# A change to a kernel

A Trainium2 kernel in Tile for eight cores. Each change is traced through the code before it is run; then its result is given, and at the end why.

## The inputs

From the reference program:

~~~python
D_MODEL = 1024
BATCH = 1
SEQ = 512
DEPTH = 2
D_MIX = D_MODEL
CHUNK = 128
A_GROUPS = 4
A_WIDTH = D_MIX // 4
A_HEAD = A_WIDTH // A_GROUPS
B_GROUPS = 4
B_WIDTH = D_MIX // 4
CONV_W = 3
C_HEADS = 4
C_WIDTH = D_MIX // 2
C_HEAD = C_WIDTH // C_HEADS
ROPE_BASE = 10000.0
D_PROJ = 2 * A_WIDTH + 3 * B_WIDTH + 4 * C_WIDTH
D_FF = 2816
MACARON = 0.5
EPS = 1e-6
kernel_name = "hybrid_gmlp_shortconv_retention_macaron"
_drawn_inputs = setup_float32
def setup_float32(seed: int = 0) -> dict:
    key = jax.random.key(0)
    ks = jax.random.split(key, 18)
    f32 = jnp.float32
    def w(k, shape, fan_in):
        return jax.random.normal(k, shape, f32) * (fan_in ** -0.5)
    def gain(k, shape):
        return 1.0 + 0.1 * jax.random.normal(k, shape, f32)
    return {
        "x": jax.random.normal(ks[0], (BATCH, SEQ, D_MODEL), f32),
        "ffn1_norm": gain(ks[1], (DEPTH, D_MODEL)),
        "ffn1_w_gate": w(ks[2], (DEPTH, D_MODEL, D_FF), D_MODEL),
        "ffn1_w_up": w(ks[3], (DEPTH, D_MODEL, D_FF), D_MODEL),
        "ffn1_w_down": w(ks[4], (DEPTH, D_FF, D_MODEL), D_FF),
        "mix_norm": gain(ks[5], (DEPTH, D_MODEL)),
        "w_in": w(ks[6], (DEPTH, D_MODEL, D_PROJ), D_MODEL),
        "gmlp_v_norm": gain(ks[7], (DEPTH, A_WIDTH)),
        "gmlp_w_s": w(ks[8], (DEPTH, A_GROUPS, CHUNK, CHUNK), CHUNK),
        "gmlp_b_s": 1.0 + 0.1 * jax.random.normal(ks[9], (DEPTH, A_GROUPS, CHUNK), f32),
        "conv_w": w(ks[10], (DEPTH, CONV_W, B_WIDTH), CONV_W),
        "ret_gn": gain(ks[11], (DEPTH, C_WIDTH)),
        "w_out": w(ks[12], (DEPTH, D_MIX, D_MODEL), D_MIX),
        "ffn2_norm": gain(ks[13], (DEPTH, D_MODEL)),
        "ffn2_w_gate": w(ks[14], (DEPTH, D_MODEL, D_FF), D_MODEL),
        "ffn2_w_up": w(ks[15], (DEPTH, D_MODEL, D_FF), D_MODEL),
        "ffn2_w_down": w(ks[16], (DEPTH, D_FF, D_MODEL), D_FF),
        "final_norm": gain(ks[17], (D_MODEL,)),
    }
def setup_float32(seed=0):
    import zlib
    import numpy as np
    out = dict(_drawn_inputs(seed))
    spreads = {}
    factors = {}
    for name, (base, spread) in spreads.items():
        noise = np.random.default_rng([zlib.crc32(name.encode()), seed]).standard_normal(out[name].shape)
        drawn = base * np.exp(spread * noise) if base else spread * noise
        out[name] = __import__('jax').numpy.asarray(drawn.astype(out[name].dtype))
    for name, factor in factors.items():
        out[name] = (out[name] * factor).astype(out[name].dtype)
    return out
def setup_inputs():
    return {k: jnp.asarray(v).astype(jnp.bfloat16) for k, v in setup_float32(0).items()}
~~~

## The kernel

This version passes the check below. Lines that stand in the diff are not repeated here, as marked.

~~~python
import math
import ml_dtypes
import numpy as np
import concourse.bass as bass
from concourse import mybir
BF = mybir.dt.bfloat16
F32 = mybir.dt.float32
ALU = mybir.AluOpType
ACT = mybir.ActivationFunctionType
SYNC = mybir.DependencyInfo(mybir.DependencyClass.Sync, mybir.DependencyReason.DATA)
NCORE = 8
S, D, FF = 512, 1024, 2816
FL = FF // NCORE
DEPTH = 2
NCH = 4
KT = D // 128
EPS = 1e-6
MT = [(0, 128), (128, 128), (256, 96)]
PW = 640
ALL8 = ("core_a", "core_b", "hbm")
def input_shard_spec():
    spec = {}
    for f in ("ffn1", "ffn2"):
        spec[f + "_w_gate"] = (None, None, ALL8)
        spec[f + "_w_up"] = (None, None, ALL8)
        spec[f + "_w_down"] = (None, ALL8, None)
    spec["w_in"] = (None, ALL8, None)
    return spec
def _const_bf16():
    ident = np.eye(128, dtype=np.float64)
    a = np.arange(16)
    sel = (np.arange(128)[:, None] % 16 == a[None, :]).astype(np.float64)
    shifts = []
    for i in range(2):
        m = np.zeros((128, 128))
        for t in range(128):
            s = t - 2 + i
            if s >= 0:
                m[s, t] = 1.0
        shifts.append(m)
    halos = []
    for i in range(2):
        m = np.zeros((128, 128))
        for t in range(128):
            s = t - 2 + i
            if s < 0:
                m[128 + s, t] = 1.0
        halos.append(m)
    half = 64
    inv = np.power(np.float32(10000.0), -np.arange(half, dtype=np.float32) / np.float32(half))
    ang = (np.arange(S, dtype=np.float32)[:, None] * inv[None, :]).astype(np.float64)
    cos = np.cos(ang).reshape(NCH, 128, half).transpose(1, 0, 2).reshape(128, NCH * half)
    sin = np.sin(ang).reshape(NCH, 128, half).transpose(1, 0, 2).reshape(128, NCH * half)
    cols = [ident, sel, 0.5 * sel, *shifts, *halos, np.ones((128, 1)), np.zeros((128, 1)), cos, sin]
    return np.ascontiguousarray(np.concatenate(cols, axis=1).astype(ml_dtypes.bfloat16))
def _const_f32():
    ident16 = np.zeros((128, 16))
    ident16[:16] = np.eye(16)
    ones = np.ones((128, 128))
    neghalf = np.full((128, 1), -0.5)
    return np.ascontiguousarray(np.concatenate([ident16, ones, neghalf], axis=1).astype(np.float32))
def _const_core():
    out = np.zeros((NCORE, 128, 132), dtype=np.float64)
    t = np.arange(128)
    for c in range(NCORE):
        h = c // 2
        lg = math.log1p(-(2.0 ** (-5.0 - h)))
        scale = 128.0 ** -0.5
        mask = (t[None, :] >= t[:, None]).astype(np.float64)
        out[c, :, 0:128] = mask * (scale * np.exp(-lg * (t + 1.0)))[:, None]
        out[c, :, 128] = scale * np.exp(lg * (127.0 - t))
        out[c, :, 129] = EPS / np.exp(2.0 * lg * (t + 1.0))
        out[c, :, 130] = np.exp(lg * 128.0)
        out[c, :, 131] = 4.0 * EPS
    return np.ascontiguousarray(out.astype(np.float32))
def kernel(tc, ins, outs):
    nc = tc.nc
    G = [list(range(NCORE))]
    pid = nc.sync.partition_id()
    hd = nc.sync.snap(pid // 2)
    odd = nc.sync.snap(pid % 2)
    pid_v = nc.vector.partition_id()
    cb_np, cf_np, cc_np = _const_bf16(), _const_f32(), _const_core()
    cb_d = nc.inline_tensor(cb_np, name="const_bf")
    cf_d = nc.inline_tensor(cf_np, name="const_f32")
    cc_d = nc.inline_tensor(cc_np, name="const_core")
    import contextlib
    with contextlib.ExitStack() as es:
        cst = es.enter_context(tc.sbuf_pool(name="cst", bufs=1))
# ... lines 90 to 98 stand in the diff
        o = 0
        ident = cb[:, 0:128]
        sel1 = cb[:, 128:144]
        selh = cb[:, 144:160]
        shift = [cb[:, 160:288], cb[:, 288:416], ident]
        halo = [cb[:, 416:544], cb[:, 544:672]]
        ones_b = cb[:, 672:673]
        cosv = cb[:, 674:674 + 256].rearrange("p (n f) -> p n f", n=NCH)
        sinv = cb[:, 930:930 + 256].rearrange("p (n f) -> p n f", n=NCH)
        ident16 = cf[0:16, 0:16]
        ones16 = cf[0:16, 16:144]
        neghalf = cf[:, 144:145]
        decay = cc[:, 0:128]
        zeta = cc[:, 128:129]
        epsc = cc[:, 129:130]
        gamc = cc[:, 130:131]
        eps4 = cc[:, 131:132]
        xs = [cst.tile([128, D], BF, name=f"xs{n}") for n in range(NCH)]
        nc.sync.dma_start(out=xs[0][:], in_=ins["x"][0, 0:128, :])
        nc.sync.dma_start(out=cb[:], in_=cb_d[:])
        nc.sync.dma_start(out=cf[:], in_=cf_d[:])
        gB = cst.tile([128, D], BF, name="gB")
        nc.sync.dma_start(out=gB[:], in_=ins["ffn1_norm"][0:1, :].to_broadcast([128, D]))
        warm = cst.tile([128, 1], F32, name="warm")
        nc.scalar.activation(warm[0:16, :], cf[0:16, 144:145], ACT.Silu)
        W = {}
        def ffn_tiles(l, f):
            W[l, f] = (
                wts.tile([128, KT, FL], BF, name=f"wg{l}{f}"),
                wts.tile([128, KT, FL], BF, name=f"wu{l}{f}"),
                wts.tile([128, 3, D], BF, name=f"wd{l}{f}"),
            )
        def ffn_loads(l, f):
            wg, wu, wd = W[l, f]
            out = []
            for nm, t in (("gate", wg), ("up", wu)):
                src = ins[f"{f}_w_{nm}"][l].rearrange("(k p) f -> p k f", p=128)
                for k in range(0, KT, 4):
                    out.append((t[:, k:k + 4, :], src[:, k:k + 4, :]))
            for j, (m0, mw) in enumerate(MT):
                out.append((wd[0:mw, j, :], ins[f"{f}_w_down"][l, m0:m0 + mw, :]))
            return out
        for l in range(DEPTH):
            for f in ("ffn1", "ffn2"):
                ffn_tiles(l, f)
        def emit_load(pair, after=None):
            d = nc.sync.dma_start(out=pair[0], in_=pair[1])
            if after is not None:
# ... lines 147 to 162 stand in the diff
            ins["mix_norm"][1], ins["ffn2_norm"][1], None,
        ]
        g8 = cst.tile([8, 6, 128], BF, name="g8")
        for i, s_ in enumerate(gsrc):
            src = ins["final_norm"][:] if s_ is None else s_
            nc.sync.dma_start(out=g8[:, i, :], in_=src.rearrange("(k p) -> k p", p=128))
        nc.sync.dma_start(out=cc[:], in_=cc_d[bass.ds(pid, 1)].rearrange("o p f -> (o p) f"))
        wraw = [None] * DEPTH
        wst = [None] * DEPTH
        win = [wts.tile([128, KT, PW], BF, name=f"win{l}") for l in range(DEPTH)]
        wout = [wts.tile([128, D], BF, name=f"wout{l}") for l in range(DEPTH)]
        wsn = [cst.tile([128, 128], BF, name=f"wsn{l}") for l in range(DEPTH)]
        wsT = [cst.tile([128, 128], BF, name=f"wsT{l}") for l in range(DEPTH)]
        bsc = [cst.tile([128, 1], BF, name=f"bsc{l}") for l in range(DEPTH)]
        bsh = [cst.tile([128, 1], F32, name=f"bsh{l}") for l in range(DEPTH)]
        vgB = [cst.tile([128, 32], BF, name=f"vgB{l}") for l in range(DEPTH)]
        cwB = [cst.tile([128, 3, 32], BF, name=f"cwB{l}") for l in range(DEPTH)]
        gnB = [cst.tile([128, 64], BF, name=f"gnB{l}") for l in range(DEPTH)]
        def mix_small_loads(l, after=None):
            def ld(o_, i_):
                emit_load((o_, i_), after)
            ld(wout[l][0:32, :], ins["w_out"][l, bass.ds(pid * 32, 32), :])
            ld(wout[l][32:64, :], ins["w_out"][l, bass.ds(pid * 32 + 256, 32), :])
            ld(wout[l][64:128, :], ins["w_out"][l, bass.ds(pid * 64 + 512, 64), :])
            ld(wsn[l][:], ins["gmlp_w_s"][l, bass.ds(hd, 1)].rearrange("o t s -> (o t) s"))
            ld(bsc[l][:], ins["gmlp_b_s"][l, bass.ds(hd, 1)].rearrange("o (t u) -> (o t) u", u=1))
            ld(vgB[l][:], ins["gmlp_v_norm"][l:l + 1, bass.ds(pid * 32, 32)].to_broadcast([128, 32]))
            ld(gnB[l][:], ins["ret_gn"][l:l + 1, bass.ds(pid * 64, 64)].to_broadcast([128, 64]))
# ... lines 191 to 197 stand in the diff
            nc.gpsimd.affine_select(
                out=wsT[l][:], in_=tmp[:], pattern=[[1, 128]], compare_op=ALU.is_ge,
                fill=0.0, base=0, channel_multiplier=-1,
            )
            nc.vector.tensor_scalar(bsh[l][:], bsc[l][:], 0.5, None, ALU.mult)
        def mix_win_load(l, after=None):
            wraw[l] = wts.tile([128, 3328], BF, name="wraw")
# ... lines 205 to 215 stand in the diff
                for s_ in range(2):
                    cp(dst[:, :, s_, :], src)
            vsrc = r[:, 2304:2816].rearrange("p (h s f) -> p h s f", s=2, f=64)
            for s_ in range(2):
                dst = t[:, :, 256 + 64 * s_:320 + 64 * s_].rearrange("p (h s) f -> p h s f", s=2)
                cp(dst[:, :, 0, :], vsrc[:, :, s_, :])
                cp(dst[:, :, 1, :], vsrc[:, :, 1 - s_, :])
            cp(t[:, :, 384:448], r[:, 2816:3328].rearrange("p (c f) -> p c f", c=8))
            cp(t[:, :, 448:480], r[:, 0:256].rearrange("p (c f) -> p c f", c=8))
            asrc = r[:, 256:512].rearrange("p (h s f) -> p h s f", s=2, f=32)
            for s_ in range(2):
                dst = t[:, :, 480 + 32 * s_:512 + 32 * s_].rearrange("p (h s) f -> p h s f", s=2)
                cp(dst[:, :, 0, :], asrc[:, :, s_, :])
                cp(dst[:, :, 1, :], asrc[:, :, 1 - s_, :])
# ... lines 230 to 235 stand in the diff
        NBLK = 3 * DEPTH
        NS = 2 * NCH * NBLK + DEPTH
        coll = es.enter_context(
            tc.collective(
                replica_groups=G,
                shared_outs=[t[:] for t in recv + xTg + fin + win],
                sems=NS,
            )
        )
        sem_i = [0]
        def exchange(out_ap, in_ap, **kw):
            s_ = coll.sems[sem_i[0]]
# ... lines 248 to 329 stand in the diff
            nc.vector.tensor_tensor(t2[:], qk[:], sn.unsqueeze(1).to_broadcast([128, 4, 64]), ALU.mult)
            rot = act.tile([128, 2, 2, 64], BF, name="rot")
            t1v = t1[:].rearrange("p (q h) f -> p q h f", h=2)
# ... lines 333 to 387 stand in the diff
            nc.vector.scalar_tensor_tensor(z2[:], th[:], 1.0, ab[:, 0:96], ALU.add, ALU.mult)
            st2 = act.tile([128, 6], F32, name="st2")
            mv2 = act.tile([128, 2], F32, name="mv2")
            nc.vector.bn_stats(st2[:], z2[:, 32:96])
            nc.vector.bn_aggr(mv2[:], st2[:])
            ve2 = act.tile([128, 1], F32, name="ve2")
            nc.vector.tensor_scalar(ve2[:], mv2[:, 1:2], 4.0 * EPS, None, ALU.add)
            ra = act.tile([128, 1], F32, name="ra")
# ... lines 396 to 422 stand in the diff
                nc.tensor.matmul(pd[:], yT[:], wout[l][:, j * 512:(j + 1) * 512], start=True, stop=True)
                if j == 0:
# ... lines 425 to 435 stand in the diff
            xr = act.tile([128, 128], F32, name=f"xres{n}")
            nc.vector.tensor_tensor(xr[:], ps[:, 0:128], xres[n][:], ALU.add)
            xres[n] = xr
            sq = act.tile([128, 128], BF, name="sq")
            nc.scalar.activation(sq[:], xr[:], ACT.Square)
# ... lines 441 to 446 stand in the diff
            ms = act.tile([16, 1], F32, name="ms2")
# ... lines 448 to 512 stand in the diff
~~~

## The check

Each version is built for the chip and then run in the instruction-level simulator with its race detector on. The run must end, and the outputs must be finite and agree with the reference within bounds. A version can fail by a data race, a semaphore race, a deadlock, NaN or inf, wrong values, a read of memory that it has not written, or a refusal by the build. The simulator fills memory that was never written with NaN and refuses most reads of bytes that still belong to an earlier tile. Tile gives a tile its slot at its first write; tiles of one tag take their slots in the order in which the code first writes them, while other ready work may be reordered; a deadlock over slots is found when the kernel is built.

## Change 1, to the kernel above

~~~diff
--- before.py
+++ after.py
@@ -90,9 +90,13 @@
         wts = es.enter_context(tc.sbuf_pool(name="wts", bufs=1))
         xch = es.enter_context(tc.sbuf_pool(name="xch", bufs=1))
         act = es.enter_context(tc.sbuf_pool(name="act", bufs=2))
-        pmm = es.enter_context(tc.psum_pool(name="pmm", bufs=4))
+        pmm = es.enter_context(tc.psum_pool(name="pmm", bufs=3))
         pdn = es.enter_context(tc.psum_pool(name="pdn", bufs=2))
-        psm = es.enter_context(tc.psum_pool(name="psm", bufs=2))
+        pss = es.enter_context(tc.psum_pool(name="pss", bufs=1))
+        pmx = es.enter_context(tc.psum_pool(name="pmx", bufs=1))
+        ptp = es.enter_context(tc.psum_pool(name="ptp", bufs=1))
+        EN = mybir.EngineType
+        es.enter_context(tc.manual_schedule(engines={EN.PE, EN.Activation, EN.DVE, EN.Pool}))
         cb = cst.tile([128, cb_np.shape[1]], BF, name="cb")
         cf = cst.tile([128, cf_np.shape[1]], F32, name="cf")
         cc = cst.tile([128, 132], F32, name="cc")
@@ -147,16 +151,15 @@
                 tc.add_manual_dep(d.ins, after.ins.name, SYNC, reason="pace")
             return d
         first = ffn_loads(0, "ffn1")
-        for p_ in first[:2]:
+        def load_x(n):
+            nc.sync.dma_start(out=xs[n][:], in_=ins["x"][0, n * 128:(n + 1) * 128, :])
+        for p_ in first[:4]:
             emit_load(p_)
-        for n in range(1, 2):
-            nc.sync.dma_start(out=xs[n][:], in_=ins["x"][0, n * 128:(n + 1) * 128, :])
-        for p_ in first[2:4]:
+        load_x(1)
+        for p_ in first[4:]:
             emit_load(p_)
         for n in range(2, NCH):
-            nc.sync.dma_start(out=xs[n][:], in_=ins["x"][0, n * 128:(n + 1) * 128, :])
-        for p_ in first[4:]:
-            emit_load(p_)
+            load_x(n)
         gT = cst.tile([128, 6, KT], BF, name="gT")
         gsrc = [
             ins["mix_norm"][0], ins["ffn2_norm"][0], ins["ffn1_norm"][1],
@@ -191,7 +194,7 @@
             for i in range(3):
                 ld(cwB[l][:, i, :], ins["conv_w"][l, i:i + 1, bass.ds(pid * 32, 32)].to_broadcast([128, 32]))
         def mix_small_prep(l):
-            pt = psm.tile([128, 128], BF, name="pt", tag="sm")
+            pt = ptp.tile([128, 128], BF, name="pt", tag="tp")
             nc.tensor.transpose(pt[:], wsn[l][:], ident)
             tmp = act.tile([128, 128], BF, name="wstmp")
             nc.scalar.mul(tmp[:], pt[:], 0.5)
@@ -205,11 +208,12 @@
             wst[l] = wts.tile([128, NCORE, PW], BF, name="wst")
             for j in range(2):
                 emit_load((wraw[l][:, j * 1664:(j + 1) * 1664], ins["w_in"][l, :, j * 1664:(j + 1) * 1664]), after)
-        def mix_win_stage(l):
+        def mix_win_stage_parts(l):
             r, t = wraw[l], wst[l]
             eng = nc.gpsimd
+            parts = []
             def cp(o_, i_):
-                eng.tensor_copy(o_, i_)
+                parts.append(lambda: eng.tensor_copy(o_, i_))
             for j, base in ((0, 1280), (128, 1792)):
                 src = r[:, base:base + 512].rearrange("p (h f) -> p h f", h=4)
                 dst = t[:, :, j:j + 128].rearrange("p (h s) f -> p h s f", s=2)
@@ -230,6 +234,7 @@
             for j in range(3):
                 cp(t[:, :, 544 + 32 * j:576 + 32 * j],
                    r[:, 512 + 256 * j:768 + 256 * j].rearrange("p (c f) -> p c f", c=8))
+            return parts
         recv = [xch.tile([128, D], BF, name=f"recv{n}") for n in range(NCH)]
         xTg = [xch.tile([128, NCORE, KT, 16], BF, name=f"xTg{n}") for n in range(NCH)]
         fin = [xch.tile([128, D], BF, name=f"fin{n}") for n in range(NCH)]
@@ -248,82 +253,154 @@
             sem_i[0] += 1
             inc = coll.remote_dma_broadcast_einops(out_ap, in_ap, remote_sem=s_, **kw)
             coll.wait_inc(s_, inc, acquire=[out_ap])
+        now = [0.0]
+        tasks = []
+        locks = set()
+        last_mm = [None]
+        def spawn(gen, ready, lock=None, prio=0):
+            tasks.append([ready, len(tasks), gen, lock])
+        def run_segment(t):
+            tasks.remove(t)
+            _, order, gen, lock = t
+            if lock is not None:
+                locks.add(lock)
+            try:
+                dur, delay, nlock = next(gen)
+            except StopIteration:
+                return
+            now[0] += dur
+            tasks.append([now[0] + delay, order, gen, nlock])
+        def drain_ready(until=None):
+            while True:
+                lim = now[0] if until is None else until
+                c = [t for t in tasks if t[0] <= lim and not (t[3] is not None and t[3] in locks)]
+                if not c:
+                    if until is not None:
+                        now[0] = max(now[0], until)
+                    return
+                t = min(c, key=lambda q: (q[0], q[1]))
+                now[0] = max(now[0], t[0])
+                run_segment(t)
+        def main(dur):
+            now[0] += dur
+            drain_ready()
         xT0 = [xch.tile([128, KT, 128], BF, name=f"xT0{n}") for n in range(NCH)]
         xres = [None] * NCH
         selown = cst.tile([128, 16], BF, name="selown")
         nc.vector.tensor_copy(selown[:], cb[:, bass.ds(pid_v * 16, 16)])
+        xready = {}
         def init_chunk(n):
             junk = act.tile([128, D], BF, name="junk")
             ss = act.tile([128, 1], F32, name="ss")
             nc.scalar.activation(junk[:], xs[n][:], ACT.Square, accum_out=ss[:])
+            xg = act.tile([128, D], BF, name="xg0")
+            nc.vector.tensor_tensor(xg[:], xs[n][:], gB[:], ALU.mult)
             ms = act.tile([128, 1], F32, name="ms")
             nc.vector.tensor_scalar(ms[:], ss[:], 1.0 / D, EPS, ALU.mult, ALU.add)
             rs = act.tile([128, 1], F32, name="rs")
             nc.gpsimd.tensor_tensor(rs[:], ms[:], neghalf, ALU.pow)
+            yield 0.0, 2.2, None
             xn = act.tile([128, D], BF, name="xn0")
-            nc.vector.scalar_tensor_tensor(xn[:], xs[n][:], rs[:], gB[:], ALU.mult, ALU.mult)
+            nc.vector.tensor_scalar(xn[:], xg[:], rs[:], None, ALU.mult)
+            yield 0.0, 0.5, None
             pt = pmm.tile([128, KT, 128], BF, name="pt0", tag="mm")
             for k in range(KT):
                 nc.tensor.transpose(pt[:, k, :], xn[:, k * 128:(k + 1) * 128], ident)
             nc.scalar.copy(xT0[n][:, 0:4, :], pt[:, 0:4, :])
             nc.vector.tensor_copy(xT0[n][:, 4:8, :], pt[:, 4:8, :])
+            yield 0.5, 0.6, None
+            xready[0, n] = now[0]
         def init_res(n):
-            pr = psm.tile([128, 128], F32, name="pr", tag="sm")
+            pr = pss.tile([128, 160], F32, name="ps", tag="ss")
             for k in range(KT):
                 nc.tensor.matmul(pr[:, k * 16:(k + 1) * 16], xs[n][:, k * 128:(k + 1) * 128], selown[:],
                                  start=True, stop=True)
             t = act.tile([128, 128], F32, name=f"xres{n}")
-            nc.vector.tensor_copy(t[:], pr[:])
+            nc.vector.tensor_copy(t[:], pr[:, 0:128])
             xres[n] = t
+            locks.discard("S")
+            yield 0.2, 0.0, None
+        def gains():
+            pgt = ptp.tile([128, 6, KT], BF, name="pgt", tag="tp")
+            for i in range(6):
+                nc.tensor.transpose(pgt[:, i, :], g8[:, i, :], ident[0:8, 0:8])
+            nc.vector.tensor_copy(gT[:], pgt[:])
+            yield 0.2, 0.0, None
         def xT_k(b, n, k):
             if b == 0:
                 return xT0[n][:, k, :]
             return xTg[n][:, :, k, :]
+        def send_partial(b, n, ob):
+            exchange(recv[n][:], ob[:], rearrange="R (S a) f -> S (R a) f")
+            spawn(reduce_norm(b, n), now[0] + 1.5, "S")
         def ffn(b, n, l, f):
             wg, wu, wd = W[l, f]
             pg = pmm.tile([128, 3, 128], F32, name="pg", tag="mm")
+            for j, (m0, mw) in enumerate(MT):
+                for k in range(KT):
+                    last_mm[0] = nc.tensor.matmul(pg[0:mw, j, :], wg[:, k, m0:m0 + mw], xT_k(b, n, k),
+                                                  start=(k == 0), stop=(k == KT - 1))
+                if j == 2:
+                    sg = act.tile([128, 3, 128], BF, name="sg")
+                    nc.scalar.activation(sg[:, 0:2, :], pg[:, 0:2, :], ACT.Silu)
+                    nc.scalar.activation(sg[0:96, 2, :], pg[0:96, 2, :], ACT.Silu)
+                main(0.45)
             pu = pmm.tile([128, 3, 128], F32, name="pu", tag="mm")
-            mark = None
-            for t, w in ((pg, wg), (pu, wu)):
-                for j, (m0, mw) in enumerate(MT):
-                    for k in range(KT):
-                        mm = nc.tensor.matmul(t[0:mw, j, :], w[:, k, m0:m0 + mw], xT_k(b, n, k),
-                                              start=(k == 0), stop=(k == KT - 1))
-                        if mark is None:
-                            mark = mm
-            sg = act.tile([128, 3, 128], BF, name="sg")
-            nc.scalar.activation(sg[:, 0:2, :], pg[:, 0:2, :], ACT.Silu)
-            nc.scalar.activation(sg[0:96, 2, :], pg[0:96, 2, :], ACT.Silu)
+            for j, (m0, mw) in enumerate(MT):
+                for k in range(KT):
+                    last_mm[0] = nc.tensor.matmul(pu[0:mw, j, :], wu[:, k, m0:m0 + mw], xT_k(b, n, k),
+                                                  start=(k == 0), stop=(k == KT - 1))
+                if j < 2:
+                    main(0.45)
+            now[0] += 0.45
+            spawn(ffn_down(b, n, sg, pu, wd), now[0] - 1.0)
+            drain_ready()
+        def ffn_down(b, n, sg, pu, wd):
             h = act.tile([128, 3, 128], BF, name="h")
             nc.vector.tensor_tensor(h[:, 0:2, :], sg[:, 0:2, :], pu[:, 0:2, :], ALU.mult)
             nc.vector.tensor_tensor(h[0:96, 2, :], sg[0:96, 2, :], pu[0:96, 2, :], ALU.mult)
+            yield 0.0, 1.0, None
             ob = act.tile([128, D], BF, name="ob")
             for j in range(2):
                 pd = pdn.tile([128, 512], F32, name="pd", tag="dn")
                 for kk, (m0, mw) in enumerate(MT):
-                    nc.tensor.matmul(pd[:], h[0:mw, kk, :], wd[0:mw, kk, j * 512:(j + 1) * 512],
-                                     start=(kk == 0), stop=(kk == 2))
+                    last_mm[0] = nc.tensor.matmul(pd[:], h[0:mw, kk, :], wd[0:mw, kk, j * 512:(j + 1) * 512],
+                                                  start=(kk == 0), stop=(kk == 2))
                 if j == 0:
                     nc.vector.tensor_copy(ob[:, 0:512], pd[:])
                 else:
                     nc.scalar.copy(ob[:, 512:1024], pd[:])
-            exchange(recv[n][:], ob[:], rearrange="R (S a) f -> S (R a) f")
-            return mark
+            yield 1.3, 0.6, None
+            send_partial(b, n, ob)
         state = {}
         def mixer(b, n, l):
             pa = pmm.tile([128, 448], F32, name="pa", tag="mm")
+            lhs = [xTg[n][:].rearrange("p R k r -> p (R k r)").rearrange("p (r k) -> p r k", k=KT)[:, :, k]
+                   for k in range(KT)]
+            for k in range(KT):
+                last_mm[0] = nc.tensor.matmul(pa[:], lhs[k], win[l][:, k, 0:448], start=(k == 0), stop=(k == KT - 1))
+                if k % 2 == 1 and k < KT - 1:
+                    main(0.38)
+            now[0] += 0.38
+            spawn(mix_ret(b, n, l, pa), now[0] - 1.0)
+            drain_ready()
             pb = pmm.tile([128, 192], F32, name="pb", tag="mm")
-            mark = None
             for k in range(KT):
-                lhs = xTg[n][:].rearrange("p R k r -> p (R k r)").rearrange("p (r k) -> p r k", k=KT)[:, :, k]
-                mm = nc.tensor.matmul(pa[:], lhs, win[l][:, k, 0:448], start=(k == 0), stop=(k == KT - 1))
-                mark = mark or mm
-                nc.tensor.matmul(pb[:], lhs, win[l][:, k, 448:640], start=(k == 0), stop=(k == KT - 1))
+                last_mm[0] = nc.tensor.matmul(pb[:], lhs[k], win[l][:, k, 448:640], start=(k == 0), stop=(k == KT - 1))
+            now[0] += 0.64
+            spawn(mix_ab(b, n, l, pb), now[0] - 1.0)
+            drain_ready()
+        def mix_ret(b, n, l, pa):
             y = act.tile([128, 128], BF, name="y")
+            state["y", n] = y
             cs = cosv[:, n, :]
             sn = sinv[:, n, :]
             qk = act.tile([128, 4, 64], BF, name="qk")
             nc.scalar.copy(qk[:], pa[:, 0:256].rearrange("p (a f) -> p a f", f=64))
+            vb = act.tile([128, 128], BF, name="vb")
+            nc.scalar.copy(vb[:], pa[:, 256:384])
+            sgg = act.tile([128, 64], BF, name="sgg")
+            nc.scalar.activation(sgg[:], pa[:, 384:448], ACT.Silu)
             t1 = act.tile([128, 4, 64], BF, name="t1")
             t2 = act.tile([128, 4, 64], BF, name="t2")
             nc.vector.tensor_tensor(t1[:], qk[:], cs.unsqueeze(1).to_broadcast([128, 4, 64]), ALU.mult)
@@ -333,55 +410,67 @@
             t2v = t2[:].rearrange("p (q h) f -> p q h f", h=2)
             nc.vector.tensor_tensor(rot[:, :, 0, :], t1v[:, :, 0, :], t2v[:, :, 1, :], ALU.subtract)
             nc.vector.tensor_tensor(rot[:, :, 1, :], t1v[:, :, 1, :], t2v[:, :, 0, :], ALU.add)
-            pT = pmm.tile([128, 2, 128], BF, name="pT", tag="mm")
+            if n < NCH - 1:
+                vz = act.tile([128, 128], BF, name="vz")
+                nc.vector.tensor_scalar(vz[:], vb[:], zeta, None, ALU.mult)
+            sg2 = act.tile([128, 64], BF, name="sg2")
+            nc.gpsimd.tensor_tensor(sg2[:], sgg[:], gnB[l][:], ALU.mult)
+            yield 0.0, 2.3, None
+            pT = ptp.tile([128, 2, 128], BF, name="pT", tag="tp")
             for q in range(2):
                 nc.tensor.transpose(pT[:, q, :], rot[:, q, :, :], ident)
             qkT = act.tile([128, 2, 128], BF, name="qkT")
             nc.scalar.copy(qkT[:], pT[:])
-            vb = act.tile([128, 128], BF, name="vb")
-            nc.scalar.copy(vb[:], pa[:, 256:384])
-            sgg = act.tile([128, 64], BF, name="sgg")
-            nc.scalar.activation(sgg[:], pa[:, 384:448], ACT.Silu)
-            nc.gpsimd.tensor_tensor(sgg[:], sgg[:], gnB[l][:], ALU.mult)
-            psc = psm.tile([128, 128], F32, name="psc", tag="sm")
-            nc.tensor.matmul(psc[:], qkT[:, 1, :], qkT[:, 0, :], start=True, stop=True)
+            yield 0.12, 0.6, "mx"
+            mx = pmx.tile([128, 448], F32, name="mx", tag="mx")
+            state["mx", n] = mx
+            nc.tensor.matmul(mx[:, 0:128], qkT[:, 1, :], qkT[:, 0, :], start=True, stop=True)
             scm = act.tile([128, 128], BF, name="scm")
-            nc.vector.tensor_tensor(scm[:], psc[:], decay, ALU.mult)
-            pr = psm.tile([128, 128], F32, name="pret", tag="sm")
-            nc.tensor.matmul(pr[:], scm[:], vb[:], start=True, stop=(n == 0))
+            nc.vector.tensor_tensor(scm[:], mx[:, 0:128], decay, ALU.mult)
+            yield 0.06, 0.5, None
+            pr = mx[:, 128:256]
+            nc.tensor.matmul(pr, scm[:], vb[:], start=True, stop=(n == 0))
             if n > 0:
-                nc.tensor.matmul(pr[:], qkT[:, 0, :], state["bf"][:], start=False, stop=True)
+                nc.tensor.matmul(pr, qkT[:, 0, :], state["bf"][:], start=False, stop=True)
             if n < NCH - 1:
-                vz = act.tile([128, 128], BF, name="vz")
-                nc.vector.tensor_scalar(vz[:], vb[:], zeta, None, ALU.mult)
-                pk = pmm.tile([128, 128], F32, name="pk", tag="mm")
-                nc.tensor.matmul(pk[:], rot[:, 1, :, :], vz[:], start=True, stop=True)
-                sf = act.tile([128, 128], F32, name="sf")
-                if n == 0:
-                    nc.vector.tensor_copy(sf[:], pk[:])
-                else:
-                    nc.vector.scalar_tensor_tensor(sf[:], state["f"][:], gamc, pk[:], ALU.mult, ALU.add)
-                sb_ = act.tile([128, 128], BF, name="sbf")
-                nc.scalar.copy(sb_[:], sf[:])
-                state["f"], state["bf"] = sf, sb_
+                nc.tensor.matmul(mx[:, 256:384], rot[:, 1, :, :], vz[:], start=True, stop=True)
             st = act.tile([128, 6], F32, name="st")
             mv = act.tile([128, 2], F32, name="mv")
-            nc.vector.bn_stats(st[:], pr[:])
+            nc.vector.bn_stats(st[:], pr)
             nc.vector.bn_aggr(mv[:], st[:])
             ve = act.tile([128, 1], F32, name="ve")
             nc.vector.tensor_scalar(ve[:], mv[:, 1:2], epsc, None, ALU.add)
             rc = act.tile([128, 1], F32, name="rc")
             nc.gpsimd.tensor_tensor(rc[:], ve[:], neghalf, ALU.pow)
             yt = act.tile([128, 64], F32, name="yt")
-            nc.vector.scalar_tensor_tensor(yt[:], pr[:, 0:64], mv[:, 0:1], sgg[:], ALU.subtract, ALU.mult)
+            nc.vector.scalar_tensor_tensor(yt[:], mx[:, 128:192], mv[:, 0:1], sg2[:], ALU.subtract, ALU.mult)
+            if n < NCH - 1:
+                sf = act.tile([128, 128], F32, name="sf")
+                if n == 0:
+                    nc.vector.tensor_copy(sf[:], mx[:, 256:384])
+                else:
+                    nc.vector.scalar_tensor_tensor(sf[:], state["f"][:], gamc, mx[:, 256:384], ALU.mult, ALU.add)
+                sb_ = act.tile([128, 128], BF, name="sbf")
+                nc.scalar.copy(sb_[:], sf[:])
+                state["f"], state["bf"] = sf, sb_
+            yield 0.2, 1.7, None
+            nc.vector.tensor_scalar(y[:, 64:128], yt[:], rc[:], None, ALU.mult)
+            state["yc", n] = True
+            finish_mix(b, n, l)
+        def mix_ab(b, n, l, pb):
             ab = act.tile([128, 192], BF, name="ab")
             nc.scalar.copy(ab[:], pb[:])
             x2 = act.tile([128, 96], BF, name="x2")
             nc.scalar.activation(x2[:], pb[:, 0:96], ACT.Square)
+            z = act.tile([128, 32], BF, name="z")
+            nc.vector.tensor_tensor(z[:], ab[:, 128:160], ab[:, 160:192], ALU.mult)
             t3 = act.tile([128, 96], BF, name="t3")
             nc.vector.tensor_scalar(t3[:], x2[:], 0.044715, 1.0, ALU.mult, ALU.add)
             t4 = act.tile([128, 96], BF, name="t4")
             nc.vector.tensor_tensor(t4[:], t3[:], ab[:, 0:96], ALU.mult)
+            z3 = act.tile([128, 3, 32], BF, name="z3")
+            nc.vector.tensor_tensor(z3[:], z[:].unsqueeze(1).to_broadcast([128, 3, 32]), cwB[l][:], ALU.mult)
+            yield 0.0, 2.2, None
             th = act.tile([128, 96], BF, name="th")
             nc.scalar.activation(th[:], t4[:], ACT.Tanh, scale=math.sqrt(2.0 / math.pi))
             z2 = act.tile([128, 96], F32, name="z2")
@@ -396,27 +485,38 @@
             nc.gpsimd.tensor_tensor(ra[:], ve2[:], neghalf, ALU.pow)
             vn = act.tile([128, 32], F32, name="vn")
             nc.vector.scalar_tensor_tensor(vn[:], z2[:, 32:64], mv2[:, 0:1], vgB[l][:], ALU.subtract, ALU.mult)
+            yield 0.0, 1.9, None
+            while ("mx", n) not in state:
+                yield 0.0, 0.1, None
+            mx = state["mx", n]
             vnb = act.tile([128, 32], BF, name="vnb")
             nc.vector.tensor_scalar(vnb[:], vn[:], ra[:], None, ALU.mult)
-            psv = psm.tile([128, 64], F32, name="psv", tag="sm")
-            nc.tensor.matmul(psv[:, 0:32], wsT[l][:], vnb[:], start=True, stop=True)
-            z = act.tile([128, 32], BF, name="z")
-            nc.vector.tensor_tensor(z[:], ab[:, 128:160], ab[:, 160:192], ALU.mult)
-            z3 = act.tile([128, 3, 32], BF, name="z3")
-            nc.vector.tensor_tensor(z3[:], z[:].unsqueeze(1).to_broadcast([128, 3, 32]), cwB[l][:], ALU.mult)
+            nc.tensor.matmul(mx[:, 384:416], wsT[l][:], vnb[:], start=True, stop=True)
             terms = [(shift[i], z3[:, i, :]) for i in range(3)]
             if n > 0:
                 terms += [(halo[i], state["z3"][:, i, :]) for i in range(2)]
             for i, (m_, v_) in enumerate(terms):
-                nc.tensor.matmul(psv[:, 32:64], m_, v_, start=(i == 0), stop=(i == len(terms) - 1))
+                nc.tensor.matmul(mx[:, 416:448], m_, v_, start=(i == 0), stop=(i == len(terms) - 1))
             state["z3"] = z3
-            nc.vector.scalar_tensor_tensor(y[:, 0:32], psv[:, 0:32], bsh[l][:], z2[:, 0:32], ALU.add, ALU.mult)
-            nc.vector.tensor_tensor(y[:, 32:64], psv[:, 32:64], ab[:, 96:128], ALU.mult)
-            nc.vector.tensor_scalar(y[:, 64:128], yt[:], rc[:], None, ALU.mult)
-            pyT = psm.tile([128, 128], BF, name="pyT", tag="sm")
+            y = state["y", n]
+            nc.vector.scalar_tensor_tensor(y[:, 0:32], mx[:, 384:416], bsh[l][:], z2[:, 0:32], ALU.add, ALU.mult)
+            nc.vector.tensor_tensor(y[:, 32:64], mx[:, 416:448], ab[:, 96:128], ALU.mult)
+            yield 0.2, 0.3, None
+            state["yab", n] = True
+            finish_mix(b, n, l)
+        def finish_mix(b, n, l):
+            if not (state.get(("yc", n)) and state.get(("yab", n))):
+                return
+            locks.discard("mx")
+            for k_ in ("yc", "yab", "mx"):
+                del state[k_, n]
+            spawn(mix_out(b, n, l, state["y", n]), now[0] + 0.3)
+        def mix_out(b, n, l, y):
+            pyT = ptp.tile([128, 128], BF, name="pyT", tag="tp")
             nc.tensor.transpose(pyT[:], y[:], ident)
             yT = act.tile([128, 128], BF, name="yT")
             nc.vector.tensor_copy(yT[:], pyT[:])
+            yield 0.06, 0.4, None
             ob = act.tile([128, D], BF, name="ob")
             for j in range(2):
                 pd = pdn.tile([128, 512], F32, name="pd", tag="dn")
@@ -425,11 +525,11 @@
                     nc.vector.tensor_copy(ob[:, 0:512], pd[:])
                 else:
                     nc.scalar.copy(ob[:, 512:1024], pd[:])
-            exchange(recv[n][:], ob[:], rearrange="R (S a) f -> S (R a) f")
-            return mark
+            yield 0.43, 0.6, None
+            send_partial(b, n, ob)
         def reduce_norm(b, n):
             sel = sel1 if b % 3 == 1 else selh
-            ps = psm.tile([128, 160], F32, name="ps", tag="sm")
+            ps = pss.tile([128, 160], F32, name="ps", tag="ss")
             for k in range(KT):
                 nc.tensor.matmul(ps[:, k * 16:(k + 1) * 16], recv[n][:, k * 128:(k + 1) * 128], sel,
                                  start=True, stop=True)
@@ -441,6 +541,7 @@
             xg = act.tile([128, KT, 16], F32, name="xg")
             nc.gpsimd.tensor_tensor(xg[:], xr[:].rearrange("p (k r) -> p k r", r=16),
                                     gT[:, b, :].unsqueeze(2).to_broadcast([128, KT, 16]), ALU.mult)
+            yield 0.2, 0.9, None
             for k in range(KT):
                 nc.tensor.matmul(ps[0:16, 128:129], sq[:, k * 16:(k + 1) * 16], ones_b,
                                  start=(k == 0), stop=(k == KT - 1))
@@ -448,65 +549,70 @@
             nc.vector.tensor_scalar(ms[:], ps[0:16, 128:129], 1.0 / D, EPS, ALU.mult, ALU.add)
             rs = act.tile([16, 1], F32, name="rs2")
             nc.gpsimd.tensor_tensor(rs[:], ms[:], neghalf[0:16, :], ALU.pow)
+            yield 0.1, 1.2, None
             dg = act.tile([16, 16], F32, name="dg")
             nc.vector.tensor_scalar(dg[:], ident16, rs[:], None, ALU.mult)
+            yield 0.0, 0.25, None
             nc.tensor.matmul(ps[:, 144:160], ones16, dg[:], start=True, stop=True)
             xn = act.tile([128, KT, 16], BF, name="xn")
             xo = xn[:]
             if b % 3 == 0:
                 xo = xn[:].rearrange("p k r -> p (k r)").rearrange("p (r k) -> p k r", k=KT)
             nc.vector.tensor_tensor(xo, xg[:], ps[:, 144:160].unsqueeze(1).to_broadcast([128, KT, 16]), ALU.mult)
+            locks.discard("S")
             if b < NBLK - 1:
+                yield 0.05, 0.5, None
                 exchange(xTg[n][:], xn[:], repeat="R p k r -> S p R k r")
+                xready[b + 1, n] = now[0] + 1.6
                 return
+            yield 0.05, 0.3, None
             pf = pmm.tile([16, D], BF, name="pf", tag="mm")
             for k in range(KT):
                 nc.tensor.transpose(pf[:, k * 128:(k + 1) * 128], xn[:, k, :], ident)
             fo = act.tile([16, D], BF, name="fo")
             nc.scalar.copy(fo[:, 0:512], pf[:, 0:512])
             nc.vector.tensor_copy(fo[:, 512:1024], pf[:, 512:1024])
+            yield 0.4, 0.6, None
             exchange(fin[n][:], fo[:], repeat="R a f -> S (R a) f")
             nc.sync.dma_start(out=outs[0][0, n * 128:(n + 1) * 128, :], in_=fin[n][:])
-        for n in range(NCH):
-            init_chunk(n)
-        pgt = psm.tile([128, 6, KT], BF, name="pgt", tag="sm")
-        for i in range(6):
-            nc.tensor.transpose(pgt[:, i, :], g8[:, i, :], ident[0:8, 0:8])
-        nc.vector.tensor_copy(gT[:], pgt[:])
+        def win_task(l):
+            for fn in mix_win_stage_parts(l):
+                fn()
+                yield 0.0, 0.6, None
+            exchange(win[l][:], wst[l][:], rearrange="R p S c -> S p R c")
+            mix_small_prep(l)
+        def load_task(pieces, gap):
+            for p_ in pieces:
+                p_(last_mm[0])
+                yield 0.0, gap, None
         mix_win_load(0)
         mix_small_loads(0)
-        mix_win_stage(0)
         for n in range(NCH):
-            init_res(n)
-        pending = {}
-        for j, p_ in enumerate(ffn_loads(0, "ffn2")):
-            pending.setdefault(1 + j // 2, []).append(p_)
-        for j, p_ in enumerate(ffn_loads(1, "ffn1")):
-            pending.setdefault(6 + j // 2, []).append(p_)
-        for j, p_ in enumerate(ffn_loads(1, "ffn2")):
-            pending.setdefault(12 + j // 2, []).append(p_)
-        step = 0
+            spawn(init_chunk(n), [3.0, 8.5, 12.0, 13.0][n])
+        spawn(gains(), 12.0)
+        for n in range(NCH):
+            spawn(init_res(n), [7.0, 11.0, 14.5, 15.0][n], "S")
+        spawn(win_task(0), 19.0)
+        def ld(p_):
+            return lambda mm: emit_load(p_, mm)
+        later = [ld(p_) for p_ in ffn_loads(0, "ffn2")]
+        later += [lambda mm: mix_win_load(1, mm), lambda mm: mix_small_loads(1, mm)]
+        later += [ld(p_) for p_ in ffn_loads(1, "ffn1")]
+        later += [ld(p_) for p_ in ffn_loads(1, "ffn2")]
+        spawn(load_task(later, 2.6), 22.0)
+        spawn(win_task(1), 48.0)
         for b in range(NBLK):
             l, w = divmod(b, 3)
             for n in range(NCH):
+                while (b, n) not in xready or xready[b, n] > now[0]:
+                    t_ = [t[0] for t in tasks if not (t[3] is not None and t[3] in locks)]
+                    nxt = min(t_) if t_ else now[0]
+                    if (b, n) in xready:
+                        nxt = min(nxt, xready[b, n])
+                    drain_ready(max(nxt, now[0]))
                 if w == 1:
-                    mark = mixer(b, n, l)
+                    mixer(b, n, l)
                 else:
-                    mark = ffn(b, n, l, "ffn1" if w == 0 else "ffn2")
-                for p_ in pending.get(step, []):
-                    emit_load(p_, mark)
-                if step == 0:
-                    exchange(win[0][:], wst[0][:], rearrange="R p S c -> S p R c")
-                    mix_small_prep(0)
-                if step == 4:
-                    mix_win_load(1, mark)
-                    mix_small_loads(1, mark)
-                    mix_win_stage(1)
-                if step == 7:
-                    exchange(win[1][:], wst[1][:], rearrange="R p S c -> S p R c")
-                    mix_small_prep(1)
-                if step >= 1:
-                    pb_, pn_ = divmod(step - 1, NCH)
-                    reduce_norm(pb_, pn_)
-                step += 1
-        reduce_norm(NBLK - 1, NCH - 1)
+                    ffn(b, n, l, "ffn1" if w == 0 else "ffn2")
+        while tasks:
+            drain_ready(min(t[0] for t in tasks if not (t[3] is not None and t[3] in locks)))
~~~

### Trace

1. The diff in order.
   - Pools: `pmm` 4→3, `psm` is replaced by `pss`, `pmx`, `ptp` with one buffer each; `manual_schedule` covers PE, Activation, DVE and Pool.
   - Loads: the order of `xs` and the first FFN weights changes.
   - `mix_small_prep`: `pt` moves to tag "tp".
   - `mix_win_stage_parts`: returns a list of lambdas instead of issuing copies.
   - Scheduler: `now`, `tasks`, `locks`, `spawn`, `drain_ready`, `main`; it decides the trace order of the generators.
   - `init_chunk`, `init_res`, `gains`, `ffn`, `ffn_down`, `mixer`, `mix_ret`, `mix_ab`, `mix_out`, `reduce_norm` become segments; one bank `mx` holds five results.
   - Driver: `win_task(0)` at 19.0, `load_task` at 22.0, `win_task(1)` at 48.0; the block loop waits on `xready`.

2. PSUM space. 3+2+1+1+1 = 8 banks. `pt0` and `pf` are 1024 × 2 = 2048 B, `mx` is 448 × 4 = 1792 B, `ps` is 640 B. All fit one bank each, and the total is exactly the eight banks that the Trainium skill's PSUM page gives.

3. Do groups sharing `mx` clear one another? The PSUM page says a first matmul clears written-bits, not data, over the whole bank. The `pr` pair, `scm` then `state["bf"]`, is emitted with no `yield` between; the conv terms are likewise consecutive. No other `start=True` falls inside an open group, and finished columns keep their data. Closed by the absence of a `yield` inside each group.

4. Do single-buffer tags interleave? Each "tp" tile is written and evacuated within one segment. "ss" is held under lock "S" until `locks.discard("S")`, after the last read of `ps`. "mx" is held from `yield 0.12, 0.6, "mx"` to `finish_mix`, which needs both `yc` and `yab`. Held.

5. Do the lambdas capture the last `o_`, `i_`? They close over the parameters of `cp`, and each call of `cp` has its own scope. Each lambda keeps its own pair.

6. "mm" has three slots. `pu` is read in the first segment of `ffn_down`, spawned at `now[0] - 1.0`, so the following `drain_ready()` runs it at once. The same holds for `pa` and `pb`. No slot waits for a read traced behind the next main tile.

7. New question: who writes `win[0]` before `mixer` reads it? The only printed writer is `exchange(win[l][:], wst[l][:], ...)` in `win_task`, after every part. The old code emitted that exchange at step 0, before the first mixer. The new one sits behind `fn()` / `yield 0.0, 0.6, None` for each part. Parts: 4 for the two `j` ranges, 4 for `vsrc`, 1, 1, 4 for `asrc`, 3 at the end: 17. The exchange is reached no earlier than 19.0 + 17 × 0.6 = 29.2. The loop tests only `(b, n) not in xready or xready[b, n] > now[0]`; nothing there mentions `win`.

8. Run the clock for block 0, first trip. `init_chunk(0)`: 3.0, 5.2, 5.7, then +0.5 and +0.6 gives `xready[0,0]` = 6.8. `ffn(0,0)` spends six times 0.45 plus 0.2 for `init_res(0)`, ending at 9.7. Its `ffn_down` continues at 10.7 and takes 1.3, to 12.0. Chunk 1's last transposes end at 13.0, so `xready[0,1]` = 13.6. The partial of chunk 0 is sent near 13.0, and `reduce_norm(0,0)` is ready at 14.5.

9. Middle trips. `ffn(0,1)` runs from 13.6; other segments add to it (`init_res(2)` 0.2, `reduce_norm` 0.2 and 0.1, two `init_chunk` 0.5 each, and others), ending near 18.05. Chunks 2 and 3 are ready by then. `reduce_norm(0,0)` sends at about 18.5, so `xready[1,0]` ≈ 20.1. `ffn(0,2)` runs 18.05 to about 22.05, including 1.3 for the previous down projection; three window parts are issued, at about 20.25, 21.15 and 22.05.

10. Last trip of block 0. `ffn(0,3)` runs from 22.05. Parts 4 to 7 are issued at about 23.15, 24.45, 25.45 and 26.35. With 1.3 for `ffn_down(0,2)` and the segments of `reduce_norm(0,1)`, it ends near 26.4. `xready[1,0]` ≈ 20.1 is already past, so the `while` is not entered and `mixer(1,0)` is traced at about 26.4, after roughly 7 of 17 parts.

11. Can the drains inside `mixer` bring the exchange forward? `matmul(pa[:], lhs[k], win[l][:, k, 0:448], ...)` for k = 0 and 1 is traced before the first `main(0.38)`. Each part re-arms 0.6 later than its own run; ten more parts need at least 6 units. So all eight reads for `pa`, and those for `pb`, are traced before the exchange. Small errors in the clock do not close a gap of nearly three units below even the 29.2 minimum.

12. Does dependency tracking repair it? The read is traced first, so the later exchange becomes a write after that read, not its producer. `wts.tile(... name=f"win{l}")` has no printed earlier write. The PE therefore reads bytes nothing has filled. The lines left out near the collective could not contain this exchange, since `wst[0]` is not yet staged.

13. A remaining place: `z3` has two buffers and chunk n's is read by `mix_ab` of n+1 behind the "mx" lock, while n+2's is written in an early segment. A tight cadence could trap it as a slot cycle, but the timing is close and it lies behind the first mixer. `wst` and `wraw` of layer 1 start near 40 to 48, after layer 0's uses, so they are ordered.

14. Weighing. The PSUM packing and locks hold. The read of `win[0]` ahead of its only writer follows from a fixed trace-time clock and is the same on every schedule. It precedes any effect of the `z3` question. The forecast is a read of never-written memory in the first mixer's projection; NaN downstream would be its consequence.

Verdict before the run: it reads memory that it has not written, or goes out of bounds (chance of passing: 8 in 100).

### Result

The version deadlocked.

~~~text
concourse.bass_interp.DeadlockException: Deadlock detected!
Tile z3_1007 (needed by I-1008, InstTensorTensor from kernel.py::472) is waiting for a slot of tag 'z3' (without tag= or offset=, a tile's tag is its name) of pool 'act' (bufs=2); all of that tag's slots are held by z3_795, z3_874.
If the tiles on a line above must be live at the same time, raise bufs= for their tag or give some of them another tag.
Core 0, ins I-1009, InstTensorScalarPtr from kernel.py::457 deadlocked waiting for instruction I-1008, InstTensorTensor from kernel.py::472 to start in instruction I-1009
Core 0, ins I-1013, InstTensorTensor from kernel.py::429 deadlocked waiting for instruction I-1009, InstTensorScalarPtr from kernel.py::457 to start in instruction I-1013
Core 0, ins I-1021, InstTensorScalarPtr from kernel.py::205 deadlocked waiting for instruction I-1013, InstTensorTensor from kernel.py::429 to start in instruction I-1021
Core 0, ins I-1023, InstMatmult from kernel.py::516 deadlocked waiting for instruction I-1009, InstTensorScalarPtr from kernel.py::457 to complete in instruction I-1023
Core 0, ins I-1025, InstTensorCopy from kernel.py::518 deadlocked waiting for instruction I-1023, InstMatmult from kernel.py::516 to complete in instruction I-1025
Core 0, ins I-1025, InstTensorCopy from kernel.py::518 deadlocked waiting for instruction I-1021, InstTensorScalarPtr from kernel.py::205 to start in instruction I-1025
Core 0, ins I-1026, InstMatmult from kernel.py::432 deadlocked waiting for instruction I-1013, InstTensorTensor from kernel.py::429 to complete in instruction I-1026
Core 0, ins I-1026, InstMatmult from kernel.py::432 deadlocked waiting for instruction I-1023, InstMatmult from kernel.py::516 to start in instruction I-1026
Core 0, ins I-1027, InstMatmult from kernel.py::434 deadlocked waiting for instruction I-1013, InstTensorTensor from kernel.py::429 to complete in instruction I-1027
Core 0, ins I-1027, InstMatmult from kernels/kernel.p
~~~

## Trying a fix

Step 13 names the slot cycle: z3_1007 (I-1008) stands ahead of the work that frees z3_795 or z3_874. Steps 7 to 12 name the hidden fault, confirmed by I-1021: line 205 writes `bsh` only there. Repairs need more `z3` slots, bounded chunks in flight, and producers traced before consumers.

~~~diff
--- before.py
+++ after.py
@@ -469,5 +469,5 @@
             t4 = act.tile([128, 96], BF, name="t4")
             nc.vector.tensor_tensor(t4[:], t3[:], ab[:, 0:96], ALU.mult)
-            z3 = act.tile([128, 3, 32], BF, name="z3")
+            z3 = act.tile([128, 3, 32], BF, name=f"z3{n % 2}")
             nc.vector.tensor_tensor(z3[:], z[:].unsqueeze(1).to_broadcast([128, 3, 32]), cwB[l][:], ALU.mult)
             yield 0.0, 2.2, None
@@ -509,4 +509,5 @@
                 return
             locks.discard("mx")
+            state["done"] = (b, n)
             for k_ in ("yc", "yab", "mx"):
                 del state[k_, n]
@@ -576,5 +577,16 @@
             exchange(fin[n][:], fo[:], repeat="R a f -> S (R a) f")
             nc.sync.dma_start(out=outs[0][0, n * 128:(n + 1) * 128, :], in_=fin[n][:])
+        staged = set()
+        sent = [0]
+        need = {0: 0, 2: 7, 3: 16, 5: 23}
+        def can_start(b, n):
+            if (b, n) not in xready or xready[b, n] > now[0]:
+                return False
+            if b % 3 != 1:
+                return sent[0] >= need[b]
+            return b // 3 in staged and (n < 2 or state.get("done", (0, 0)) >= (b, n - 2))
         def win_task(l):
+            while wraw[l] is None:
+                yield 0.0, 0.6, None
             for fn in mix_win_stage_parts(l):
                 fn()
@@ -582,7 +594,9 @@
             exchange(win[l][:], wst[l][:], rearrange="R p S c -> S p R c")
             mix_small_prep(l)
+            staged.add(l)
         def load_task(pieces, gap):
             for p_ in pieces:
                 p_(last_mm[0])
+                sent[0] += 1
                 yield 0.0, gap, None
         mix_win_load(0)
@@ -605,10 +619,9 @@
             l, w = divmod(b, 3)
             for n in range(NCH):
-                while (b, n) not in xready or xready[b, n] > now[0]:
+                while not can_start(b, n):
                     t_ = [t[0] for t in tasks if not (t[3] is not None and t[3] in locks)]
-                    nxt = min(t_) if t_ else now[0]
-                    if (b, n) in xready:
-                        nxt = min(nxt, xready[b, n])
-                    drain_ready(max(nxt, now[0]))
+                    if xready.get((b, n), 0.0) > now[0]:
+                        t_.append(xready[b, n])
+                    drain_ready(max(min(t_), now[0]))
                 if w == 1:
                     mixer(b, n, l)
~~~

Two `z3` tags give four slots, 384 bytes more per partition. A mixer starts only after chunk n-2 has finished, so two slots suffice for `rot` and `ab`. `win`, `bsh` and later FFN weights are traced before their readers; the piece counts are 7, 7+2+7 = 16 and 23. The waiting loop now advances past an old `xready`. The remaining risks are another slot cycle under the changed order, or a fault in a left-out part. Chance of passing: 77 in 100.

The patched version passed the check.

The run confirms that the patch as a whole passes the check; the patched version was not run on a chip. It cures the slot cycle, and it gives up overlap: chunk n's mixer waits for chunk n-2. No run tests the gates alone. "confirmed by I-1021" is too strong: I-1021 fits `bsh`, but the message names no layer. By the code, the wait for chunk n-2 would not be enough without the second tag: chunk n-2's `z3` is still to be read by chunk n-1.

## Why change 1 failed

The message gives the rule: a new tile waits until a slot of its tag is free. Chunk n's `z3` has its last read in chunk n+1's third segment, behind delays of 2.2 and 1.9 and the wait for `mx`, and under `manual_schedule` the engines keep the traced order. The halo reads run on the PE behind I-1026, which needs `scm` from I-1013, and I-1013 stands behind the blocked I-1008 on the Vector engine; this closes the cycle. Before change 1, `mixer` traced chunk n+1's halo reads before chunk n+2 began, so two slots were enough.

On a chip. The build stops while the instructions are being ordered, so no program exists and nothing reaches a chip.

The trace in hindsight. Step 13 failed. It named the trap, then dropped it because "the timing is close and it lies behind the first mixer". The delays 2.2 + 1.9 = 4.1 exceed the mixer spacing of 4 × 0.38 + 0.64 = 2.16, and still exceed it at about 3.6 with the neighbouring segments of one chunk added; the wait for `mx` can only lengthen them. A margin that is small but on the wrong side was no reason to drop the trap. Step 14 ranked by program position, though slot deadlocks are found while the kernel is built, before any read is simulated.

Steps 7 to 12 describe a separate fault that no run shows. The message supports their order: I-1021 fits `bsh` in `mix_small_prep`, which follows the `win` exchange without a `yield`, and it comes after I-1008. If that is layer 0, mixers were already traced, and likely chunk 0's `wsT` matmul too, which step 7 missed. The patched version closes this by order of trace: `can_start` asks for the layer in `staged`, which is filled after both the exchange and `mix_small_prep`.

To carry over. When a kernel is split into segments under a fixed trace order, count for each tag how many later first writes are traced before a tile's last read, state carried to the next chunk included, and compare with `bufs`. Where the count reaches `bufs`, the build deadlocks if the last read also waits, by engine order or by data, for anything behind the blocked first write, and no other slot of the tag can come free. Settle that before faults that only a run can meet.
